# A change to a kernel

A Trainium2 kernel in raw Bass. Each change is traced through the code before it is run; then its result is given, and at the end why.

## The inputs

From the reference program:

~~~python
D_MODEL = 1024
BATCH = 1
SEQ = 256
DEPTH = 1
DEC_BATCH = 1
DEC_SEQ = 32
PAST_LEN = 512
CHUNK = 64
MIX_WIDTH = D_MODEL
GLA_HEADS = 4
GLA_VALUE_WIDTH = MIX_WIDTH // 2
GLA_KEY_WIDTH = GLA_VALUE_WIDTH // 2
GLA_HEAD_K = GLA_KEY_WIDTH // GLA_HEADS
GLA_HEAD_V = GLA_VALUE_WIDTH // GLA_HEADS
GLA_LOW_RANK = 16
GLA_GATE_NORMALIZER = 16.0
FOX_WIDTH = MIX_WIDTH - GLA_VALUE_WIDTH
FOX_HEAD_DIM = 64
FOX_HEADS = FOX_WIDTH // FOX_HEAD_DIM
FOX_Q_BLOCK = 128
IN_WIDTH = 2 * GLA_KEY_WIDTH + 2 * GLA_VALUE_WIDTH + GLA_LOW_RANK + 3 * FOX_WIDTH + FOX_HEADS
N_EXPERTS = 64
N_GROUPS = 8
TOPK_GROUPS = 4
TOP_K = 8
D_EXPERT = 256
D_SHARED = 256
ROUTED_SCALE = 2.5
EXPERT_BLOCK = 256
NORM_EPS = 1e-6
kernel_name = 'gla_fox_moe_adaln_stream_step'
_drawn_inputs = setup_inputs
def setup_inputs(seed: int = 0) -> dict:
    key = jax.random.key(seed)
    ks = jax.random.split(key, 32)
    def nrm(k, shape, s):
        return jax.random.normal(k, shape, jnp.float32) * s
    nl, d = DEPTH, D_MODEL
    return {
        'x_prompt': nrm(ks[0], (BATCH, SEQ, d), 1.0),
        'x_sample': nrm(ks[1], (DEC_BATCH, DEC_SEQ, d), 1.0),
        'state_gla': nrm(ks[2], (nl, DEC_BATCH, GLA_HEADS, GLA_HEAD_K, GLA_HEAD_V), 1.0),
        'cache_fox_k': nrm(ks[3], (nl, DEC_BATCH, PAST_LEN, FOX_HEADS, FOX_HEAD_DIM), 1.0),
        'cache_fox_v': nrm(ks[4], (nl, DEC_BATCH, PAST_LEN, FOX_HEADS, FOX_HEAD_DIM), 1.0),
        'cache_fox_logf': jax.nn.log_sigmoid(3.0 + nrm(ks[5], (nl, DEC_BATCH, PAST_LEN, FOX_HEADS), 1.0)),
        'c_prompt': nrm(ks[6], (BATCH, d), 1.0),
        'c_sample': nrm(ks[7], (DEC_BATCH, d), 1.0),
        'w_ada': nrm(ks[8], (nl, d, 6 * d), 0.5 * d ** -0.5),
        'b_ada': nrm(ks[9], (nl, 6 * d), 0.02),
        'g_norm_mix': 1.0 + nrm(ks[10], (nl, d), 0.05),
        'g_norm_ffn': 1.0 + nrm(ks[11], (nl, d), 0.05),
        'w_in': nrm(ks[12], (nl, d, IN_WIDTH), d ** -0.5),
        'w_gla_gk2': nrm(ks[13], (nl, GLA_LOW_RANK, GLA_KEY_WIDTH), GLA_LOW_RANK ** -0.5),
        'b_gla_gk': nrm(ks[14], (nl, GLA_KEY_WIDTH), 0.02),
        'g_gla_out': 1.0 + nrm(ks[15], (nl, GLA_HEAD_V), 0.05),
        'b_fox_f': jax.random.uniform(ks[16], (nl, FOX_HEADS), jnp.float32, 1.0, 5.0),
        'g_fox_out': 1.0 + nrm(ks[17], (nl, FOX_WIDTH), 0.05),
        'w_out': nrm(ks[18], (nl, MIX_WIDTH, d), MIX_WIDTH ** -0.5),
        'w_router': nrm(ks[19], (nl, d, N_EXPERTS), d ** -0.5),
        'b_router': nrm(ks[20], (nl, N_EXPERTS), 0.01),
        'w_exp_gate': nrm(ks[21], (nl, N_EXPERTS, d, D_EXPERT), d ** -0.5),
        'w_exp_up': nrm(ks[22], (nl, N_EXPERTS, d, D_EXPERT), d ** -0.5),
        'w_exp_down': nrm(ks[23], (nl, N_EXPERTS, D_EXPERT, d), D_EXPERT ** -0.5),
        'w_sh_gate': nrm(ks[24], (nl, d, D_SHARED), d ** -0.5),
        'w_sh_up': nrm(ks[25], (nl, d, D_SHARED), d ** -0.5),
        'w_sh_down': nrm(ks[26], (nl, D_SHARED, d), D_SHARED ** -0.5),
        'g_final': 1.0 + nrm(ks[27], (d,), 0.05),
    }
def setup_inputs(seed=0):
    import zlib
    import numpy as np
    out = dict(_drawn_inputs(seed))
    spreads = {}
    factors = {'cache_fox_logf': 2.96, 'b_gla_gk': 4.904, 'g_gla_out': 2.952, 'g_fox_out': 3.51}
    for name, (base, spread) in spreads.items():
        noise = np.random.default_rng([zlib.crc32(name.encode()), seed]).standard_normal(out[name].shape)
        drawn = base * np.exp(spread * noise) if base else spread * noise
        out[name] = jnp.asarray(drawn.astype(out[name].dtype))
    for name, factor in factors.items():
        out[name] = (out[name] * factor).astype(out[name].dtype)
    return out
~~~

## The kernel

This version passes the check below. Parts that the changes do not touch are left out, as marked.

~~~python
from contextlib import ExitStack
import concourse.bass as bass
from concourse import mybir
ALU = mybir.AluOpType
ACT = mybir.ActivationFunctionType
AX = mybir.AxisListType.X
F32 = mybir.dt.float32
BF16 = mybir.dt.bfloat16
I32 = mybir.dt.int32
P = 128
D = 1024
KC = D // P
NP_, NS_ = 256, 32
N = NP_ + NS_
TN = [128, 128, 32]
T0 = [0, 128, 256]
PAST = 512
GH, GK, GV = 4, 64, 128
FH, FD = 8, 64
LR = 16
E, DE = 64, 256
NG, TOPG, TOPK = 8, 4, 8
RSCALE = 2.5
EPS = 1e-6
NEG = -1e30
BLK = 64
C_GQ, C_GK, C_GV, C_GG, C_LR, C_FQ, C_FK, C_FV, C_FF = 0, 256, 512, 1024, 1536, 1552, 2064, 2576, 3088
SLOT = 2048
def layer(nc, x_prompt, x_sample, state_gla, cache_fox_k, cache_fox_v, cache_fox_logf, c_prompt, c_sample,
          w_ada, b_ada, g_norm_mix, g_norm_ffn, w_in, w_gla_gk2, b_gla_gk, g_gla_out, b_fox_f, g_fox_out,
# ... lines 31 to 33 left out
    place = {"at": nc.sbuf_base + (-nc.sbuf_base) % 64}
    def sb_at(name, shape, dt, at):
        return nc.alloc_sbuf_tensor_at(name, shape, dt, offset=at)
    def sb(name, shape, dt=F32):
        size = 2 if dt == BF16 else 4
        for s in shape[1:]:
            size *= s
        at = place["at"]
        place["at"] = at + size + (-size) % 64
        return sb_at(name, shape, dt, at)
    ident = sb("ident", [P, P])
    ones = sb("ones", [P, P])
    upper = sb("upper", [P, P])
    lower = sb("lower", [P, P])
    glamask = sb("glamask", [P, BLK])
    identb = sb("identb", [P, P], BF16)
    causal = sb("causal", [P, P], BF16)
    epst = sb("epst", [P, 1])
# ... lines 52 to 67 left out
    scT = sb("scT", [P, KC, 2])
    xT = sb("xT", [P, KC, N])
    rstdB = sb("rstdB", [P, N])
    hT = sb("hT", [P, KC, N])
    base = place["at"]
    RING = base
    NSLOT = 12
    FRONT = 6
    ring = [sb_at(f"ring{i}", [P, SLOT], F32, RING + 8192 * i) for i in range(NSLOT)]
# ... lines 77 to 119 left out
    assert place["at"] <= nc.sbuf_usable_end, (place["at"], nc.sbuf_usable_end)
    place["at"] = RING + 8192 * NSLOT
    acc = sb("acc", [P, KC, N])
    h2T = sb("h2T", [P, KC, N])
    actT = sb("actT", [P, 2, N])
    sil = sb("sil", [P, 2, N])
    wT = sb("wT", [E, N])
    wm = sb("wm", [E, N])
    sc = sb("sc", [P, 3, E])
    ch = sb("ch", [P, 3, E])
    top = sb("top", [P, NG, 8])
# ... lines 131 to 134 left out
    r_c = sb("r_c", [P, E])
    r_n = sb("r_n", [P, 1])
    wrt = sb("wrt", [P, 3, E])
    yout = sb("yout", [P, 3, D])
    sq2 = sb("sq2", [P, KC, N])
    assert place["at"] <= nc.sbuf_usable_end, (place["at"], nc.sbuf_usable_end)
    psum = nc.alloc_psum_tensor("psum", [P, 8 * 512], F32)
    bank = [psum[:, 512 * i:512 * i + 512] for i in range(8)]
    ada_d = nc.dram_tensor("ada_d", [2, 6, D], F32, kind="Internal").ap()
    crow_d = nc.dram_tensor("crow_d", [2, FH, N], F32, kind="Internal").ap()
    srow_d = nc.dram_tensor("srow_d", [FH, PAST], F32, kind="Internal").ap()
    def sem(name):
        return ctx.enter_context(nc.semaphore(name))
    s = {n: sem(n) for n in (
        "x_in c_in small_in cache_in state_in consts zeros xT_ps xT_ok sq_ok ssq_ps rstd_ok rinv_ok xn_ok sc_ok ada_ps ada_row ada_out adaT_in "
        "gain_ok hT_ok z_ps z_act z_dve narrow_ps glr_ok ff_ok lf_abs lf_ln logf_ok f_out crow_ps crow_ok crow_out rows_in ones_ok "
        "tok_ps tok_act tok_dve kv_out cK_ps cK_act cK_dve gate_ps gate_x gate_abs gate_ln cum_ok gexp_ok gprod_ok klT_ps klT_ok aT_ps aT_ok "
        "upd_ps state_ok st_out go_ps go_ok sc_ps max_ok exp_ok pT_ps pT_ok po_ps po_ok ssq_act rs_act on_ok mT_ps mT_act mT_dve "
        "mix_ps x1_ok d_chain a_chain w_used x2_sq h2n_ok h2_ok rt_ps rt_sc wrt_ok wT_ps wT_ok wm_ok gu_ps sil_ok su_ok act_ok "
        "dn_ps dn_ok fin_ok y_ps y_ok out_done").split()}
    ring_in = [sem(f"ring_in{i}") for i in range(NSLOT)]
    wa = w_ada[0].rearrange("(p k) n -> p k n", k=KC)
    wi = w_in[0].rearrange("(p k) n -> p k n", k=KC)
    wo = w_out[0].rearrange("(j p) n -> p j n", p=P)
    GROUPS = [C_GQ, C_GV, C_GG, C_FQ, C_FK, C_FV]
# ... lines 160 to 169 left out
    at, slots_of, loads, owner, waits_of, turn = 0, [], [0] * NSLOT, {}, [], []
    for n, (_, w) in enumerate(pieces):
        assert w == 1 or at % 2 == 0
        sl = [(at + i) % FRONT for i in range(w)]
# ... lines 174 to 181 left out
    NPIECE = len(pieces)
    def piece_in(eng, n):
        eng.wait_ge(ring_in[slots_of[n][0]], 16 * turn[n])
    def piece(n):
        return ring[slots_of[n][0]] if pieces[n][1] == 1 else pair[slots_of[n][0] // 2]
    SHARED = 6
# ... lines 188 to 190 left out
    PER = 4
# ... lines 192 to 207 left out
    SMALL = 16 * len(small)
    NKEY = (128, 256, PAST + NS_)
    def score(u):
        b = 4 + 2 * (u % 2)
        return psum[:, 512 * b:512 * b + 1024]
    def divide(dve, i, link):
        n = TN[i]
        dve.wait_ge(s["po_ps"], 8 * i + 8)
        link(dve.reciprocal(rinv[0:n, 8 * i:8 * i + 8], rsum[0:n, 8 * i:8 * i + 8]))
        dve.tensor_tensor(o_tok[0:n, i, 512:1024].rearrange("t (h d) -> t h d", h=FH),
                          bank[2 + i % 2][0:n, :].rearrange("t (h d) -> t h d", h=FH),
                          rinv[0:n, 8 * i:8 * i + 8].unsqueeze(2).broadcast_to([n, FH, FD]), ALU.mult).then_inc(s["po_ok"], 1)
    def update(b, c):
        w = 2 * (b // 2) % 4 + c
        return bank[2 if b == 4 else b % 2][:, GV * w:GV * w + GV]
    def inter(i, q):
        if i == 2:
            return bank[q][:, 0:256]
        return bank[6 + q][:, 256 * i:256 * i + 256]
    def silu_gate(i):
        return toks[0:TN[i], 1, i, :]
    @block.sync
    def _(sp):
        for i, (src, tn) in enumerate(((x_prompt[0, 0:128], 128), (x_prompt[0, 128:256], 128), (x_sample[0], 32))):
            sp.dma_start(x_tok[0:tn, i, :], src).then_inc(s["x_in"], 16)
        for n, (src, w) in enumerate(pieces):
            if waits_of[n] >= 0:
                sp.wait_ge(s["w_used"], waits_of[n] + 1)
            dst = piece(n)[:, :]
            if w == 2:
                dst = dst.rearrange("p (k n) -> p k n", n=src.shape[2])
            sp.dma_start(dst, src).then_inc(ring_in[slots_of[n][0]], 16)
        sp.wait_ge(s["x1_ok"], KC)
        sp.wait_ge(s["kv_out"], 96)
        sp.wait_ge(s["st_out"], 64)
        sp.wait_ge(s["f_out"], 32)
        for q, w, k in ((0, w_sh_gate, KC), (1, w_sh_up, KC), (2, w_sh_down, 2)):
            sp.dma_start(ring[SHARED + q][:, :], w[0].rearrange("(p k) n -> p (k n)", k=k)).then_inc(ring_in[SHARED + q], 16)
        def expert(u, e):
            for q, w, k in ((0, w_exp_gate, KC), (1, w_exp_up, KC), (2, w_exp_down, 2)):
                src = w[0].rearrange("e (p k) n -> e p (k n)", k=k)[bass.ds(e, 1)].rearrange("e p n -> (e p) n")
                sp.dma_start(ring[3 * u + q][:, :], src).then_inc(ring_in[3 * u + q], 16)
        for u in range(PER):
            sp.wait_ge(s["w_used"], NPIECE + (1 if u == 2 else 0))
            expert(u, u)
        with sp.Fori(1, E // PER) as it:
            for u in range(PER):
                sp.wait_ge(s["w_used"], sp.snap(it * PER + (NPIECE + 1 + u + 1 - PER)))
                expert(u, sp.snap(it * PER + u))
    @block.scalar
    def _(act):
        act.dma_start(cT[:, 0, :], c_prompt[0].rearrange("(p k) -> p k", k=KC)).then_inc(s["c_in"], 16)
# ... lines 260 to 375 left out
        for i in range(3):
            act.activation(sc[0:TN[i], i, :], bank[5][0:TN[i], E * i:E * i + E], ACT.Sigmoid).then_inc(s["rt_sc"], 1)
        act.wait_ge(s["gu_ps"], 1)
        for j in range(2):
            act.activation(sil[:, j, :], bank[j][:, 0:N], ACT.Silu).then_inc(s["sil_ok"], 1)
        with act.Fori(0, E) as e:
            act.wait_ge(s["gu_ps"], act.snap(e + 2))
            act.wait_ge(s["act_ok"], act.snap(2 * e + 2))
            for j in range(2):
                act.activation(sil[:, j, :], bank[j][:, 0:N], ACT.Silu).then_inc(s["sil_ok"], 1)
        for k in range(KC):
            act.wait_ge(s["fin_ok"], k + 1)
            act.activation(sq2[:, k, :], acc[:, k, :], ACT.Square).then_inc(s["x2_sq"], 1)
        act.wait_ge(s["ssq_ps"], 3)
        act.activation(rstdB[:, :], bank[6][:, 0:N], ACT.Sqrt, bias=epst[:, 0:1], scale=1.0 / D).then_inc(s["rstd_ok"], 1)
        for i in range(3):
# ... lines 392 to 396 left out
    def _(pool):
        z = s["zeros"]
        pool.memset(ident[:, :], 0.0).then_inc(z, 1)
        pool.memset(ssq5[:, :, :], 1.0).then_inc(z, 1)
        pool.memset(identb[:, :], 0.0).then_inc(z, 1)
        pool.memset(ones[:, :], 1.0).then_inc(z, 1)
        pool.memset(causal[:, :], 0.0).then_inc(z, 1)
        pool.memset(epst[:, :], EPS).then_inc(z, 1)
        pool.wait_ge(z, 6)
        for t in (ident, identb):
            pool.affine_select(out=t[:, :], in_=t[:, :], compare_op=ALU.not_equal, fill=1.0, base=0,
                               pattern=[[-1, P]], channel_multiplier=1).then_inc(z, 1)
        pool.affine_select(out=upper[:, :], in_=ones[:, :], compare_op=ALU.is_ge, fill=0.0, base=0,
                           pattern=[[1, P]], channel_multiplier=-1).then_inc(z, 1)
        pool.affine_select(out=lower[:, :], in_=ones[:, :], compare_op=ALU.is_gt, fill=0.0, base=0,
                           pattern=[[-1, P]], channel_multiplier=1).then_inc(z, 1)
        pool.wait_ge(z, 10)
        pool.affine_select(out=glamask[0:BLK, :], in_=ones[0:BLK, 0:BLK], compare_op=ALU.is_ge, fill=0.0, base=0,
                           pattern=[[1, BLK]], channel_multiplier=-1).then_inc(z, 1)
        pool.wait_ge(z, 11)
        pool.affine_select(out=glamask[BLK:P, :], in_=ones[BLK:P, 0:BLK], compare_op=ALU.is_ge, fill=0.0, base=0,
                           pattern=[[1, BLK]], channel_multiplier=-1).then_inc(z, 1)
        pool.wait_ge(z, 12)
        pool.affine_select(out=causal[:, :], in_=causal[:, :], compare_op=ALU.is_ge, fill=NEG, base=0,
                           pattern=[[-1, P]], channel_multiplier=1).then_inc(s["consts"], 1)
        pool.wait_ge(s["consts"], 1)
        pool.memset(qA[FD:FD + 2, :, :], 1.0).then_inc(s["ones_ok"], 1)
        pool.wait_ge(s["ones_ok"], 1)
        pool.memset(kA[FD:FD + 2, :, :], 1.0).then_inc(s["ones_ok"], 1)
        pool.wait_ge(s["ones_ok"], 2)
        pool.wait_ge(s["xT_ps"], 8)
        pool.memset(kS[FD:FD + 2, :, :], 1.0).then_inc(s["ones_ok"], 1)
        pool.wait_ge(s["ones_ok"], 3)
        pool.memset(a_t[:, :, :, :, :], 0.0).then_inc(z, 1)
        pool.wait_ge(s["logf_ok"], 1)
        pool.dma_start(f_prompt[0, 0].rearrange("(i p) h -> p i h", p=P), logf[:, 0:2, :]).then_inc(s["f_out"], 16)
        pool.dma_start(f_sample[0, 0], logf[0:NS_, 2, :]).then_inc(s["f_out"], 16)
        pool.wait_ge(s["crow_ok"], 3)
        pool.dma_start(crow_d.rearrange("a h n -> h a n"), crow[:, :, :]).then_inc(s["crow_out"], 16)
        pool.dma_start(srow_d, srow[:, :]).then_inc(s["crow_out"], 16)
        pool.wait_ge(s["crow_out"], 32)
        pool.wait_ge(s["ones_ok"], 3)
        pool.dma_start(qA[FD + 1:FD + 2, :, :], crow_d[0:1]).then_inc(s["rows_in"], 16)
        pool.dma_start(kA[FD:FD + 1, :, :], crow_d[1:2]).then_inc(s["rows_in"], 16)
        pool.dma_start(kS[FD:FD + 1, :, :], srow_d.rearrange("(o h) n -> o h n", o=1)).then_inc(s["rows_in"], 16)
        pool.wait_ge(s["state_ok"], 10)
        for c in range(2):
            pool.dma_start(st_prompt[0, 0, 2 * c:2 * c + 2].rearrange("h k v -> (h k) v"), states[:, 3, c, :]).then_inc(s["st_out"], 16)
            pool.dma_start(st_sample[0, 0, 2 * c:2 * c + 2].rearrange("h k v -> (h k) v"), states[:, 5, c, :]).then_inc(s["st_out"], 16)
        pool.wait_ge(s["tok_dve"], 9)
        for q, (kp, ks_) in enumerate(((k_prompt, k_sample), (v_prompt, v_sample))):
            for i in range(2):
                pool.dma_start(kp[0, 0, 128 * i:128 * i + 128].rearrange("t h d -> t (h d)"), toks[:, 2 + q, i, :]).then_inc(s["kv_out"], 16)
            pool.dma_start(ks_[0, 0].rearrange("t h d -> t (h d)"), toks[0:NS_, 2 + q, 2, :]).then_inc(s["kv_out"], 16)
        pool.wait_ge(s["kv_out"], 96)
        pool.wait_ge(s["st_out"], 64)
        pool.wait_ge(s["f_out"], 32)
    @block.tensor
    def _(pe):
        mm, tr = nc.tensor.matmul, nc.tensor.transpose
# ... lines 457 to 464 left out
        def sumsq(src, sem_, n0):
            for k in range(KC):
                pe.wait_ge(sem_, n0 + k + 1)
                last = mm(bank[6][:, 0:N], ones[:, :], src[:, k, :], start=k == 0, stop=k == KC - 1)
            last.then_inc(s["ssq_ps"], 1)
        sumsq(sq, s["sq_ok"], 0)
        def ada(r):
            for k in range(KC):
                n = k if r == 0 else FIRST_R1 + KC * (r - 1) + k
                piece_in(pe, n)
                for j in range(4):
                    last = mm(bank[5][32 * j:32 * j + 2, :], scT[:, k, :], piece(n)[:, 512 * j:512 * j + 512],
                              start=k == 0, stop=k == KC - 1, tile_position=(0, 32 * j))
                last.then_inc(s["w_used"], 1)
            pe.wait_ge(s["w_used"], FIRST_WIN if r == 0 else FIRST_R1 + KC * r)
            mm(bank[7][0:2, 0:2], ident[:, 0:2], ident[:, 0:2], start=True, stop=True).then_inc(s["ada_ps"], 1)
# ... lines 481 to 544 left out
        def blocks():
            for b in range(5):
                i, pb, n = b // 2, 64 * (b % 2), BLK if b < 4 else NS_
                yield b, i, pb, n
        for b, i, pb, n in blocks():
# ... lines 550 to 559 left out
        for b, i, pb, n in blocks():
# ... lines 561 to 567 left out
        for b, i, pb, n in blocks():
# ... lines 569 to 598 left out
        def transposed(u):
            i, n = u // 8, TN[u // 8]
            pe.wait_ge(s["exp_ok"], u + 1)
            if u >= 2:
                pe.wait_ge(s["pT_ok"], u - 1)
            for t in range((NKEY[i] + P - 1) // P):
                w = min(P, NKEY[i] - P * t)
                last = tr(bank[u % 2][0:w, n * t:n * t + n], prob[u % 2][0:n, P * t:P * t + w], ident[0:n, 0:n])
            last.then_inc(s["pT_ps"], 1)
# ... lines 608 to 659 left out
        def gate_up(q0):
            for j in range(2):
                for w in range(2):
                    wt = ring[q0 + w][:, :].rearrange("p (k n) -> p k n", k=KC)
                    for k in range(KC):
                        last = mm(bank[j + 2 * w][:, 0:N], wt[:, k, j::2], h2T[:, k, :], start=k == 0, stop=k == KC - 1)
            last.then_inc(s["gu_ps"], 1)
        def down(q0, wait_dn):
            wt = ring[q0 + 2][:, :].rearrange("p (j n) -> p j n", j=2)
            for k in range(KC):
                wait_dn(k)
                for j in range(2):
                    last = mm(bank[5 + k % 2][:, 0:N], wt[:, j, k::KC], actT[:, j, :], start=j == 0, stop=j == 1)
                last.then_inc(s["dn_ps"], 1)
        def used(n):
            pe.wait_ge(s["dn_ps"], n)
            mm(bank[7][0:2, 0:2], ident[:, 0:2], ident[:, 0:2], start=True, stop=True).then_inc(s["w_used"], 1)
        for q in range(3):
            pe.wait_ge(ring_in[SHARED + q], 16)
        gate_up(SHARED)
        pe.wait_ge(s["act_ok"], 2)
        pe.wait_ge(s["rt_sc"], 3)
        pe.wait_ge(s["rstd_ok"], 2)
        down(SHARED, lambda k: pe.wait_ge(s["dn_ok"], k - 1) if k >= 2 else None)
        used(KC)
        pe.wait_ge(s["wrt_ok"], 3)
        for i in range(3):
            last = tr(bank[4][0:E, T0[i]:T0[i] + TN[i]], wrt[0:TN[i], i, :], ident[0:TN[i], 0:TN[i]])
        last.then_inc(s["wT_ps"], 1)
        with pe.Fori(0, E // PER) as it:
            for u in range(PER):
                e = it * PER + u
                q0 = PER and 3 * u
                for q in range(3):
                    pe.wait_ge(ring_in[q0 + q], pe.snap(16 * it + 16 * (loads[q0 + q] + 1)))
                pe.wait_ge(s["act_ok"], pe.snap(2 * e + 2))
                gate_up(q0)
                pe.wait_ge(s["wm_ok"], pe.snap(e + 1))
                mm(bank[4][:, 0:N], ones[0:E, :], wm[:, :], start=True, stop=True).then_inc(s["su_ok"], 1)
                pe.wait_ge(s["act_ok"], pe.snap(2 * e + 4))
                down(q0, lambda k: pe.wait_ge(s["dn_ok"], pe.snap(KC * e + (KC + k - 1))))
                used(pe.snap(KC * e + 2 * KC))
        sumsq(sq2, s["x2_sq"], KC)
        for i in range(3):
            for k in range(KC):
                if i == 0 and k == 0:
                    pe.wait_ge(s["h2n_ok"], 2)
                if k % 4 == 0 and i >= 1:
                    n = 2 * (i - 1) + k // 4
# ... lines 709 to 713 left out
    def _(dve):
        chain = [0]
        def link(ins):
            chain[0] += 1
            ins.then_inc(s["d_chain"], 1)
            dve.wait_ge(s["d_chain"], chain[0])
        def over_k(ap):
            return ap.unsqueeze(1).broadcast_to([P, KC, N])
# ... lines 722 to 728 left out
        def modulation(r):
            dve.wait_ge(s["small_in"], SMALL)
            dve.wait_ge(s["adaT_in"], 96 if r else 32)
            m = adaT[:, 2 * r:2 * r + 2, :, :]
            link(dve.tensor_tensor(m, m, b_adaT[:, 2 * r:2 * r + 2, :].unsqueeze(2).broadcast_to([P, 2, 2, KC]), ALU.add))
# ... lines 734 to 801 left out
        def by_block(t, c):
            return t[:, c, 0:NP_].rearrange("p (b n) -> p b n", n=BLK)
        for c in range(2):
            def col(at):
                return g_t[:, c, at:NP_:BLK].unsqueeze(2).broadcast_to([P, 4, BLK])
            def scol(at):
                return g_t[:, c, at:at + 1].broadcast_to([P, NS_])
# ... lines 809 to 821 left out
        link(dve.tensor_copy(kl_tok[:, 0:2, :], bank[4][:, :].rearrange("p (i n) -> p i n", i=2)))
        dve.tensor_copy(kl_tok[0:NS_, 2, :], bank[5][0:NS_, 0:256]).then_inc(s["klT_ok"], 1)
        dve.wait_ge(s["aT_ps"], 1)
        dve.wait_ge(s["zeros"], 13)
        mask = glamask[:, :].bitcast(I32)
        for q in range(2):
            dve.copy_predicated(a_t[:, q, 0:2, :, :].rearrange("p i c n -> p (i c) n"), mask.unsqueeze(1).broadcast_to([P, 4, BLK]),
# ... lines 829 to 851 left out
        def maxima(u):
            i, n = u // 8, TN[u // 8]
            dve.wait_ge(s["sc_ps"], u + 1)
            dve.tensor_reduce(nmax[0:n, u:u + 1], score(u)[0:n, 0:NKEY[i]], AX, ALU.max, negate=True).then_inc(s["max_ok"], 1)
# ... lines 856 to 898 left out
        dve.tensor_tensor(h2T[:, :, :], xT[:, :, :], over_k(rstdB[:, :]), ALU.mult).then_inc(s["h2n_ok"], 1)
# ... lines 900 to 914 left out
        for i in range(3):
# ... lines 916 to 932 left out
            link(dve.reciprocal(r_n[0:n, :], r_n[0:n, :]))
            dve.tensor_scalar(wrt[0:n, i, :], wrt[0:n, i, :], r_n[0:n, 0:1], RSCALE, ALU.mult, ALU.mult).then_inc(s["wrt_ok"], 1)
        for j in range(2):
            dve.wait_ge(s["sil_ok"], j + 1)
            dve.tensor_tensor(actT[:, j, :], bank[2 + j][:, 0:N], sil[:, j, :], ALU.mult).then_inc(s["act_ok"], 1)
        for k in range(KC):
            dve.wait_ge(s["dn_ps"], k + 1)
            dve.tensor_copy(acc[:, k, :], bank[5 + k % 2][:, 0:N]).then_inc(s["dn_ok"], 1)
        dve.wait_ge(s["wT_ps"], 1)
        dve.tensor_copy(wT[:, :], bank[4][0:E, 0:N]).then_inc(s["wT_ok"], 1)
        dve.wait_ge(s["wT_ok"], 1)
        with dve.Fori(0, E) as e:
            dve.tensor_scalar(wm[:, :], wT[:, :], ident[0:E, bass.ds(e, 1)], None, ALU.mult).then_inc(s["wm_ok"], 1)
            for j in range(2):
                dve.wait_ge(s["sil_ok"], dve.snap(2 * e + (3 + j)))
                dve.tensor_tensor(actT[:, j, :], bank[2 + j][:, 0:N], sil[:, j, :], ALU.mult).then_inc(s["wT_ok"], 1)
            dve.wait_ge(s["su_ok"], dve.snap(e + 1))
            for j in range(2):
                dve.wait_ge(s["wT_ok"], dve.snap(2 * e + (2 + j)))
                dve.tensor_tensor(actT[:, j, :], bank[4][:, 0:N], actT[:, j, :], ALU.mult).then_inc(s["act_ok"], 1)
            for k in range(KC):
                dve.wait_ge(s["dn_ps"], dve.snap(KC * e + (KC + k + 1)))
                dve.wait_ge(s["dn_ok"], dve.snap(KC * e + (k + 1)))
                dve.tensor_tensor(acc[:, k, :], bank[5 + k % 2][:, 0:N], acc[:, k, :], ALU.add).then_inc(s["dn_ok"], 1)
        dve.wait_ge(s["dn_ok"], KC * (E + 1))
        for k in range(KC):
            dve.scalar_tensor_tensor(out=acc[:, k, 0:NP_], in0=acc[:, k, 0:NP_], scalar=adaT[:, 5, 0, k:k + 1],
                                     in1=xT[:, k, 0:NP_], op0=ALU.mult, op1=ALU.add)
# ... lines 961 to 975 left out
_INS = ["x_prompt", "x_sample", "state_gla", "cache_fox_k", "cache_fox_v", "cache_fox_logf", "c_prompt", "c_sample",
        "w_ada", "b_ada", "g_norm_mix", "g_norm_ffn", "w_in", "w_gla_gk2", "b_gla_gk", "g_gla_out", "b_fox_f", "g_fox_out",
        "w_out", "w_router", "b_router", "w_exp_gate", "w_exp_up", "w_exp_down", "w_sh_gate", "w_sh_up", "w_sh_down", "g_final"]
_OUTS = [(1, NP_, D), (1, NS_, D), (1, 1, GH, GK, GV), (1, 1, GH, GK, GV), (1, 1, NP_, FH, FD), (1, 1, NP_, FH, FD),
         (1, 1, NP_, FH), (1, 1, NS_, FH, FD), (1, 1, NS_, FH, FD), (1, 1, NS_, FH)]
def kernel(**inputs):
# ... lines 982 to 987 left out
    for name in _INS:
        a = _np.ascontiguousarray(inputs[name])
        arrays[f"in_{name}"] = a
        args.append(nc.dram_tensor(f"in_{name}", a.shape, _mybir.dt.from_np(a.dtype), kind="ExternalInput").ap())
    for i, shape in enumerate(_OUTS):
        args.append(nc.dram_tensor(f"out_{i}", shape, F32, kind="ExternalOutput").ap())
# ... lines 994 to 997 left out
~~~

## The check

Each version is built for the chip and then run in the instruction-level simulator with its race detector on. The run must end, and the outputs must be finite and agree with the reference within bounds. A version can fail by a data race, a semaphore race, a deadlock, NaN or inf, wrong values, a read of memory that it has not written, or a refusal by the build. The simulator fills memory that was never written with NaN and refuses most reads of bytes that still belong to an earlier tile. The race detector takes semaphore waits and drains, with what follows from them, as order. Queue order serves between TensorE's matmuls and transposes, except in the row-tile case below; on another engine it does not order a compute instruction's write after an earlier compute instruction's read, whatever the distance. It also counts as data races, when nothing orders them, two engines on one PSUM bank and 32-partition quadrant, reads included; two matmuls from different row tiles of one tiling mode into one bank and quadrant; and two Pool instructions in which different Q7 cores both read or both write the same 16 partitions, the cores being counted from each operand's start partition. A wait on an engine's compute instruction covers its earlier compute instructions. Most reads of SBUF or PSUM bytes last written under another tensor's name are refused, padding included.

## Change 1, to the kernel above

~~~diff
--- before.py
+++ after.py
@@ -6,6 +6,7 @@
 AX = mybir.AxisListType.X
 F32 = mybir.dt.float32
 BF16 = mybir.dt.bfloat16
+F32R = mybir.dt.float32r
 I32 = mybir.dt.int32
 P = 128
 D = 1024
@@ -24,6 +25,9 @@
 EPS = 1e-6
 NEG = -1e30
 BLK = 64
+CAP = 64
+MAXB = -(-N // CAP)
+PAIRS = E // 2
 C_GQ, C_GK, C_GV, C_GG, C_LR, C_FQ, C_FK, C_FV, C_FF = 0, 256, 512, 1024, 1536, 1552, 2064, 2576, 3088
 SLOT = 2048
 def layer(nc, x_prompt, x_sample, state_gla, cache_fox_k, cache_fox_v, cache_fox_logf, c_prompt, c_sample,
@@ -45,6 +49,7 @@
     ones = sb("ones", [P, P])
     upper = sb("upper", [P, P])
     lower = sb("lower", [P, P])
+    before = sb("before", [P, P])
     glamask = sb("glamask", [P, BLK])
     identb = sb("identb", [P, P], BF16)
     causal = sb("causal", [P, P], BF16)
@@ -68,6 +73,7 @@
     scT = sb("scT", [P, KC, 2])
     xT = sb("xT", [P, KC, N])
     rstdB = sb("rstdB", [P, N])
+    hT_at = place["at"]
     hT = sb("hT", [P, KC, N])
     base = place["at"]
     RING = base
@@ -120,11 +126,10 @@
     assert place["at"] <= nc.sbuf_usable_end, (place["at"], nc.sbuf_usable_end)
     place["at"] = RING + 8192 * NSLOT
     acc = sb("acc", [P, KC, N])
+    h2T_at = place["at"]
     h2T = sb("h2T", [P, KC, N])
     actT = sb("actT", [P, 2, N])
     sil = sb("sil", [P, 2, N])
-    wT = sb("wT", [E, N])
-    wm = sb("wm", [E, N])
     sc = sb("sc", [P, 3, E])
     ch = sb("ch", [P, 3, E])
     top = sb("top", [P, NG, 8])
@@ -135,9 +140,33 @@
     r_c = sb("r_c", [P, E])
     r_n = sb("r_n", [P, 1])
     wrt = sb("wrt", [P, 3, E])
-    yout = sb("yout", [P, 3, D])
-    sq2 = sb("sq2", [P, KC, N])
+    posm = sb("posm", [P, 3, E + 2])
+    w_hl = sb("w_hl", [P, 3, 2, E + 2], F32R)
+    iota = sb("iota", [P, MAXB * CAP])
+    iota_i = sb("iota_i", [P, MAXB * CAP], I32)
+    mcount = sb("mcount", [1, PAIRS])
+    nx = sb("nx", [1, PAIRS])
+    nxc = sb("nxc", [1, PAIRS])
+    table = sb("table", [1, 2 * PAIRS], I32)
+    h2hl = sb("h2hl", [P, 2, 3, KC, P], F32R)
+    yout = sb_at("yout", [P, 3, D], F32, place["at"] - 4 * 6 * D)
+    sq2 = sb_at("sq2", [P, KC, N], F32, place["at"] - 4 * 3 * D)
+    def block_buffers(tag, two, late, outs):
+        def sb_late(name, shape, o):
+            return sb(name, shape) if late is None else sb_at(name, shape, F32, late + o)
+        def sb_outs(name, o):
+            return sb(name, [P, D], F32R) if outs is None else sb_at(name, [P, D], F32R, outs + o)
+        return dict(sel=[sb(f"sel{tag}{i}", [P, 3, 2, CAP], F32R) for i in range(two)],
+                    wp=[sb(f"wp{tag}{i}", [P, 3, 2, 2], F32R) for i in range(two)],
+                    comb=[sb(f"comb{tag}{i}", [P, N], F32R) for i in range(two)],
+                    ws=sb(f"ws{tag}", [P, 1]), xg=sb_late(f"xg{tag}", [P, KC, P], 0), sl=sb_late(f"sl{tag}", [P, DE], 4096),
+                    act=sb_late(f"act{tag}", [P, DE], 5120), actT=sb_late(f"actT{tag}", [P, 2, P], 6144),
+                    yhi=sb_outs(f"yhi{tag}", 0), ylo=sb_outs(f"ylo{tag}", 4096))
+    MB = block_buffers("m", 2, None, None)
+    OB = block_buffers("o", 1, h2T_at, hT_at)
+    tick = sb("tick", [1, 1])
     assert place["at"] <= nc.sbuf_usable_end, (place["at"], nc.sbuf_usable_end)
+    expert_w = [sb_at(f"expert_w{i}", [P, 3, SLOT], F32, RING + 3 * 8192 * i) for i in range(4)]
     psum = nc.alloc_psum_tensor("psum", [P, 8 * 512], F32)
     bank = [psum[:, 512 * i:512 * i + 512] for i in range(8)]
     ada_d = nc.dram_tensor("ada_d", [2, 6, D], F32, kind="Internal").ap()
@@ -150,8 +179,11 @@
         "gain_ok hT_ok z_ps z_act z_dve narrow_ps glr_ok ff_ok lf_abs lf_ln logf_ok f_out crow_ps crow_ok crow_out rows_in ones_ok "
         "tok_ps tok_act tok_dve kv_out cK_ps cK_act cK_dve gate_ps gate_x gate_abs gate_ln cum_ok gexp_ok gprod_ok klT_ps klT_ok aT_ps aT_ok "
         "upd_ps state_ok st_out go_ps go_ok sc_ps max_ok exp_ok pT_ps pT_ok po_ps po_ok ssq_act rs_act on_ok mT_ps mT_act mT_dve "
-        "mix_ps x1_ok d_chain a_chain w_used x2_sq h2n_ok h2_ok rt_ps rt_sc wrt_ok wT_ps wT_ok wm_ok gu_ps sil_ok su_ok act_ok "
-        "dn_ps dn_ok fin_ok y_ps y_ok out_done").split()}
+        "mix_ps x1_ok d_chain a_chain w_used x2_sq h2n_ok h2_ok rt_ps rt_sc wrt_ok gu_ps sil_ok act_ok "
+        "dn_ps dn_ok h2t_ps h2hi_ok h2lo_ok pos_ps pos_ok table_ok iota_ok pair_used ca_ps ca_ok oca_ps oca_ok fin_ok y_ps y_ok out_done").split()}
+    def block_sems(tag):
+        return {n: sem(n + tag) for n in "sel ws_comb xg_ps xg gu sl act at_ps at y_ps yhi ylo comb".split()}
+    MS, OS = block_sems("_m"), block_sems("_o")
     ring_in = [sem(f"ring_in{i}") for i in range(NSLOT)]
     wa = w_ada[0].rearrange("(p k) n -> p k n", k=KC)
     wi = w_in[0].rearrange("(p k) n -> p k n", k=KC)
@@ -217,6 +249,13 @@
         dve.tensor_tensor(o_tok[0:n, i, 512:1024].rearrange("t (h d) -> t h d", h=FH),
                           bank[2 + i % 2][0:n, :].rearrange("t (h d) -> t h d", h=FH),
                           rinv[0:n, 8 * i:8 * i + 8].unsqueeze(2).broadcast_to([n, FH, FD]), ALU.mult).then_inc(s["po_ok"], 1)
+    def num(eng, v):
+        return v if isinstance(v, int) else eng.snap(v)
+    def extra_blocks(eng, b):
+        b = num(eng, b)
+        further = eng.value_load(table[0:1, bass.ds(b, 1)], min_val=0, max_val=MAXB - 1)
+        cum = eng.value_load(table[0:1, bass.ds(num(eng, b + PAIRS), 1)], min_val=0, max_val=PAIRS * (MAXB - 1))
+        return further, cum
     def update(b, c):
         w = 2 * (b // 2) % 4 + c
         return bank[2 if b == 4 else b % 2][:, GV * w:GV * w + GV]
@@ -247,13 +286,14 @@
             for q, w, k in ((0, w_exp_gate, KC), (1, w_exp_up, KC), (2, w_exp_down, 2)):
                 src = w[0].rearrange("e (p k) n -> e p (k n)", k=k)[bass.ds(e, 1)].rearrange("e p n -> (e p) n")
                 sp.dma_start(ring[3 * u + q][:, :], src).then_inc(ring_in[3 * u + q], 16)
-        for u in range(PER):
+        for u in range(4):
             sp.wait_ge(s["w_used"], NPIECE + (1 if u == 2 else 0))
             expert(u, u)
-        with sp.Fori(1, E // PER) as it:
-            for u in range(PER):
-                sp.wait_ge(s["w_used"], sp.snap(it * PER + (NPIECE + 1 + u + 1 - PER)))
-                expert(u, sp.snap(it * PER + u))
+        with sp.Fori(1, PAIRS // 2) as it:
+            for u in range(2):
+                sp.wait_ge(s["pair_used"], sp.snap(it * 2 + (u - 1)))
+                expert(2 * u, sp.snap(it * 4 + 2 * u))
+                expert(2 * u + 1, sp.snap(it * 4 + 2 * u + 1))
     @block.scalar
     def _(act):
         act.dma_start(cT[:, 0, :], c_prompt[0].rearrange("(p k) -> p k", k=KC)).then_inc(s["c_in"], 16)
@@ -378,11 +418,42 @@
         act.wait_ge(s["gu_ps"], 1)
         for j in range(2):
             act.activation(sil[:, j, :], bank[j][:, 0:N], ACT.Silu).then_inc(s["sil_ok"], 1)
-        with act.Fori(0, E) as e:
-            act.wait_ge(s["gu_ps"], act.snap(e + 2))
-            act.wait_ge(s["act_ok"], act.snap(2 * e + 2))
-            for j in range(2):
-                act.activation(sil[:, j, :], bank[j][:, 0:N], ACT.Silu).then_inc(s["sil_ok"], 1)
+        for q in range(6):
+            i = q // 2
+            act.wait_ge(s["h2t_ps"], q + 1)
+            act.copy(h2hl[0:TN[i], 0, i, 4 * (q % 2):4 * (q % 2) + 4, :], bank[4 + q % 2][0:TN[i], :].rearrange("t (k p) -> t k p", k=4)).then_inc(s["h2hi_ok"], 1)
+        act.wait_ge(s["table_ok"], 1)
+        def gathered(B, S, n):
+            act.wait_ge(S["xg_ps"], n)
+            for q in range(2):
+                last = act.copy(B["xg"][:, 4 * q:4 * q + 4, :], bank[q][:, :].rearrange("p (k n) -> p k n", k=4))
+            last.then_inc(S["xg"], 1)
+        def silu(B, S, n):
+            act.wait_ge(S["gu"], n)
+            act.activation(B["sl"][:, :], bank[3][:, 0:DE], ACT.Silu).then_inc(S["sl"], 1)
+        def hidden_T(B, S, n):
+            act.wait_ge(S["at_ps"], n)
+            act.copy(B["actT"][:, :, :], bank[2][:, 0:2 * P].rearrange("p (j n) -> p j n", j=2)).then_inc(S["at"], 1)
+        def y_high(B, S, n):
+            act.wait_ge(S["y_ps"], n)
+            act.copy(B["yhi"][:, :], psum[:, 4 * 512:6 * 512]).then_inc(S["yhi"], 1)
+        gathered(MB, MS, 1)
+        def act_pair(b):
+            further, cum = extra_blocks(act, b)
+            silu(MB, MS, num(act, b + 1))
+            gathered(MB, MS, num(act, b + 2))
+            hidden_T(MB, MS, num(act, b + 1))
+            y_high(MB, MS, num(act, b + 1))
+            with act.If(further > 0):
+                with act.Fori(0, further) as j:
+                    n = act.snap(cum + j + 1)
+                    gathered(OB, OS, n)
+                    silu(OB, OS, n)
+                    hidden_T(OB, OS, n)
+                    y_high(OB, OS, n)
+        with act.Fori(0, PAIRS // 2) as it:
+            for u in range(2):
+                act_pair(it * 2 + u)
         for k in range(KC):
             act.wait_ge(s["fin_ok"], k + 1)
             act.activation(sq2[:, k, :], acc[:, k, :], ACT.Square).then_inc(s["x2_sq"], 1)
@@ -414,9 +485,12 @@
         pool.affine_select(out=glamask[0:BLK, :], in_=ones[0:BLK, 0:BLK], compare_op=ALU.is_ge, fill=0.0, base=0,
                            pattern=[[1, BLK]], channel_multiplier=-1).then_inc(z, 1)
         pool.wait_ge(z, 11)
+        pool.affine_select(out=before[:, :], in_=ones[:, :], compare_op=ALU.is_gt, fill=0.0, base=0,
+                           pattern=[[1, P]], channel_multiplier=-1).then_inc(z, 1)
+        pool.wait_ge(z, 12)
         pool.affine_select(out=glamask[BLK:P, :], in_=ones[BLK:P, 0:BLK], compare_op=ALU.is_ge, fill=0.0, base=0,
                            pattern=[[1, BLK]], channel_multiplier=-1).then_inc(z, 1)
-        pool.wait_ge(z, 12)
+        pool.wait_ge(z, 13)
         pool.affine_select(out=causal[:, :], in_=causal[:, :], compare_op=ALU.is_ge, fill=NEG, base=0,
                            pattern=[[-1, P]], channel_multiplier=1).then_inc(s["consts"], 1)
         pool.wait_ge(s["consts"], 1)
@@ -448,7 +522,19 @@
             for i in range(2):
                 pool.dma_start(kp[0, 0, 128 * i:128 * i + 128].rearrange("t h d -> t (h d)"), toks[:, 2 + q, i, :]).then_inc(s["kv_out"], 16)
             pool.dma_start(ks_[0, 0].rearrange("t h d -> t (h d)"), toks[0:NS_, 2 + q, 2, :]).then_inc(s["kv_out"], 16)
+        pool.wait_ge(s["x1_ok"], KC)
         pool.wait_ge(s["kv_out"], 96)
+        pool.iota(iota_i[:, :], pattern=[[1, MAXB * CAP]], base=0, channel_multiplier=0).then_inc(s["iota_ok"], 1)
+        pool.wait_ge(s["iota_ok"], 1)
+        pool.tensor_copy(iota[:, :], iota_i[:, :]).then_inc(s["iota_ok"], 1)
+        pool.wait_ge(s["iota_ok"], 2)
+        pool.memset(posm[:, :, :], -1.0).then_inc(s["iota_ok"], 1)
+        pool.wait_ge(s["iota_ok"], 3)
+        pool.memset(w_hl[:, :, :, :].bitcast(F32), 0.0).then_inc(s["iota_ok"], 1)
+        pool.wait_ge(s["iota_ok"], 4)
+        pool.wait_ge(s["x2_sq"], KC)
+        pool.wait_ge(s["ssq_ps"], 2)
+        pool.memset(h2hl[:, :, 2, :, :].bitcast(F32), 0.0).then_inc(s["iota_ok"], 1)
         pool.wait_ge(s["st_out"], 64)
         pool.wait_ge(s["f_out"], 32)
     @block.tensor
@@ -671,34 +757,123 @@
                 for j in range(2):
                     last = mm(bank[5 + k % 2][:, 0:N], wt[:, j, k::KC], actT[:, j, :], start=j == 0, stop=j == 1)
                 last.then_inc(s["dn_ps"], 1)
-        def used(n):
-            pe.wait_ge(s["dn_ps"], n)
-            mm(bank[7][0:2, 0:2], ident[:, 0:2], ident[:, 0:2], start=True, stop=True).then_inc(s["w_used"], 1)
         for q in range(3):
             pe.wait_ge(ring_in[SHARED + q], 16)
         gate_up(SHARED)
+        pe.wait_ge(s["rt_sc"], 3)
+        for q in range(6):
+            i = q // 2
+            if q >= 2:
+                pe.wait_ge(s["h2lo_ok"], q - 1)
+            for k in range(4):
+                last = tr(bank[4 + q % 2][0:TN[i], P * k:P * k + P], h2T[:, 4 * (q % 2) + k, T0[i]:T0[i] + TN[i]], ident[:, :])
+            last.then_inc(s["h2t_ps"], 1)
         pe.wait_ge(s["act_ok"], 2)
-        pe.wait_ge(s["rt_sc"], 3)
         pe.wait_ge(s["rstd_ok"], 2)
+        pe.wait_ge(s["h2lo_ok"], 6)
         down(SHARED, lambda k: pe.wait_ge(s["dn_ok"], k - 1) if k >= 2 else None)
-        used(KC)
+        pe.wait_ge(s["dn_ps"], KC)
+        mm(bank[7][0:2, 0:2], ident[:, 0:2], ident[:, 0:2], start=True, stop=True).then_inc(s["w_used"], 1)
         pe.wait_ge(s["wrt_ok"], 3)
-        for i in range(3):
-            last = tr(bank[4][0:E, T0[i]:T0[i] + TN[i]], wrt[0:TN[i], i, :], ident[0:TN[i], 0:TN[i]])
-        last.then_inc(s["wT_ps"], 1)
-        with pe.Fori(0, E // PER) as it:
-            for u in range(PER):
-                e = it * PER + u
-                q0 = PER and 3 * u
-                for q in range(3):
-                    pe.wait_ge(ring_in[q0 + q], pe.snap(16 * it + 16 * (loads[q0 + q] + 1)))
-                pe.wait_ge(s["act_ok"], pe.snap(2 * e + 2))
-                gate_up(q0)
-                pe.wait_ge(s["wm_ok"], pe.snap(e + 1))
-                mm(bank[4][:, 0:N], ones[0:E, :], wm[:, :], start=True, stop=True).then_inc(s["su_ok"], 1)
-                pe.wait_ge(s["act_ok"], pe.snap(2 * e + 4))
-                down(q0, lambda k: pe.wait_ge(s["dn_ok"], pe.snap(KC * e + (KC + k - 1))))
-                used(pe.snap(KC * e + 2 * KC))
+        pb = bank[4]
+        for i in range(3):
+            n = TN[i]
+            for j in range(i):
+                mm(pb[0:n, E * i:E * i + E], ones[:, 0:n], ch[:, j, :], start=j == 0, stop=False)
+            mm(pb[0:n, E * i:E * i + E], before[0:n, 0:n], ch[0:n, i, :], start=i == 0, stop=True)
+        for i in range(3):
+            last = mm(pb[0:1, 3 * E:4 * E], ones[0:TN[i], 0:1], ch[0:TN[i], i, :], start=i == 0, stop=i == 2)
+        last.then_inc(s["pos_ps"], 1)
+        pe.wait_ge(s["dn_ok"], KC)
+        pe.wait_ge(s["iota_ok"], 5)
+        pe.wait_ge(s["table_ok"], 1)
+        def gather(B, S, n, par):
+            pe.wait_ge(S["sel"], n)
+            for k in range(KC):
+                for q in range(6):
+                    last = mm(bank[k // 4][:, P * (k % 4):P * (k % 4) + P], h2hl[:, q % 2, q // 2, k, :],
+                              B["sel"][par][:, q // 2, :, :], start=q == 0, stop=q == 5)
+            last.then_inc(S["xg_ps"], 1)
+        def slots_out(B, S, par):
+            for i in range(3):
+                tr(bank[2][:, P * i:P * i + P], B["sel"][par][:, i, :, :].bitcast(F32), ident[:, :])
+            for i in range(3):
+                last = mm(bank[2][:, 3 * P:3 * P + 4], B["sel"][par][:, i, :, :], B["wp"][par][:, i, :, :], start=i == 0, stop=i == 2)
+            last.then_inc(S["ws_comb"], 1)
+        def gate_up_pair(B, S, w0):
+            for k in range(KC):
+                for x in range(2):
+                    last = mm(bank[3][CAP * x:CAP * x + CAP, :].rearrange("p (g n) -> p g n", g=2), B["xg"][:, k, CAP * x:CAP * x + CAP],
+                              expert_w[w0 + x][:, 0:2, DE * k:DE * k + DE], start=k == 0, stop=k == KC - 1,
+                              tile_position=(0, CAP * x))
+            last.then_inc(S["gu"], 1)
+        def hidden_T(B, S):
+            for j in range(2):
+                last = tr(bank[2][:, P * j:P * j + P], B["act"][:, j::2], ident[:, :])
+            last.then_inc(S["at_ps"], 1)
+        def down_pair(B, S, w0):
+            for half in range(2):
+                for j in range(2):
+                    for x in range(2):
+                        o = D * j + 512 * half
+                        last = mm(bank[4 + half][CAP * x:CAP * x + CAP, :], B["actT"][:, j, CAP * x:CAP * x + CAP],
+                                  expert_w[w0 + x][:, 2, o:o + 512], start=j == 0, stop=j == 1, tile_position=(0, CAP * x))
+            last.then_inc(S["y_ps"], 1)
+        def combine(B, par, k):
+            mm(bank[6 + k % 2][:, 0:N], B["yhi"][:, k::KC], B["comb"][par][:, :], start=True, stop=False)
+            return mm(bank[6 + k % 2][:, 0:N], B["ylo"][:, k::KC], B["comb"][par][:, :], start=False, stop=True)
+        gather(MB, MS, 1, 0)
+        def pe_pair(b, u, first):
+            further, cum = extra_blocks(pe, b)
+            slots_out(MB, MS, u)
+            for q in range(6):
+                turn_of = pe.snap(b * 8 + (16 + 16 * loads[6 * u + q] - 8 * u)) if not isinstance(b, int) else 16 + 16 * loads[6 * u + q]
+                pe.wait_ge(ring_in[6 * u + q], turn_of)
+            pe.wait_ge(MS["xg"], num(pe, b + 1))
+            gate_up_pair(MB, MS, 2 * u)
+            gather(MB, MS, num(pe, b + 2), 1 - u)
+            pe.wait_ge(MS["act"], num(pe, b + 1))
+            pe.wait_ge(MS["comb"], num(pe, b + 1))
+            hidden_T(MB, MS)
+            if not first:
+                pe.wait_ge(MS["ylo"], num(pe, b))
+                for k in range(KC):
+                    pe.wait_ge(s["ca_ok"], num(pe, b * KC + (k - KC - 2))) if not (isinstance(b, int) and b == 1 and k < 2) else None
+                    combine(MB, 1 - u, k).then_inc(s["ca_ps"], 1)
+            pe.wait_ge(MS["at"], num(pe, b + 1))
+            down_pair(MB, MS, 2 * u)
+            with pe.If(further > 0):
+                with pe.Fori(0, further) as j:
+                    n = pe.snap(cum + j + 1)
+                    pe.wait_ge(OS["sel"], n)
+                    pe.wait_ge(MS["xg"], num(pe, b + 2))
+                    gather(OB, OS, n, 0)
+                    slots_out(OB, OS, 0)
+                    pe.wait_ge(OS["xg"], n)
+                    gate_up_pair(OB, OS, 2 * u)
+                    pe.wait_ge(OS["act"], n)
+                    pe.wait_ge(OS["comb"], n)
+                    hidden_T(OB, OS)
+                    pe.wait_ge(OS["at"], n)
+                    pe.wait_ge(MS["ylo"], num(pe, b + 1))
+                    down_pair(OB, OS, 2 * u)
+                    pe.wait_ge(OS["ylo"], n)
+                    for k in range(KC):
+                        if k >= 2:
+                            pe.wait_ge(s["oca_ok"], pe.snap((cum + j) * KC + (k - 1)))
+                        elif not (isinstance(b, int) and b == 0):
+                            pe.wait_ge(s["ca_ok"], num(pe, b * KC))
+                        combine(OB, 0, k).then_inc(s["oca_ps"], 1)
+                    pe.wait_ge(s["oca_ok"], pe.snap((cum + j) * KC + KC))
+        for u in range(2):
+            pe_pair(u, u, u == 0)
+        with pe.Fori(1, PAIRS // 2) as it:
+            for u in range(2):
+                pe_pair(it * 2 + u, u, False)
+        pe.wait_ge(MS["ylo"], PAIRS)
+        for k in range(KC):
+            pe.wait_ge(s["ca_ok"], (PAIRS - 1) * KC + k - 1)
+            combine(MB, 1, k).then_inc(s["ca_ps"], 1)
         sumsq(sq2, s["x2_sq"], KC)
         for i in range(3):
             for k in range(KC):
@@ -822,7 +997,7 @@
         link(dve.tensor_copy(kl_tok[:, 0:2, :], bank[4][:, :].rearrange("p (i n) -> p i n", i=2)))
         dve.tensor_copy(kl_tok[0:NS_, 2, :], bank[5][0:NS_, 0:256]).then_inc(s["klT_ok"], 1)
         dve.wait_ge(s["aT_ps"], 1)
-        dve.wait_ge(s["zeros"], 13)
+        dve.wait_ge(s["zeros"], 14)
         mask = glamask[:, :].bitcast(I32)
         for q in range(2):
             dve.copy_predicated(a_t[:, q, 0:2, :, :].rearrange("p i c n -> p (i c) n"), mask.unsqueeze(1).broadcast_to([P, 4, BLK]),
@@ -935,26 +1110,94 @@
         for j in range(2):
             dve.wait_ge(s["sil_ok"], j + 1)
             dve.tensor_tensor(actT[:, j, :], bank[2 + j][:, 0:N], sil[:, j, :], ALU.mult).then_inc(s["act_ok"], 1)
+        dve.wait_ge(s["iota_ok"], 5)
+        for q in range(6):
+            i, k = q // 2, 4 * (q % 2)
+            dve.wait_ge(s["h2hi_ok"], q + 1)
+            dve.tensor_tensor(h2hl[0:TN[i], 1, i, k:k + 4, :], bank[4 + q % 2][0:TN[i], :].rearrange("t (k p) -> t k p", k=4),
+                              h2hl[0:TN[i], 0, i, k:k + 4, :].bitcast(F32), ALU.subtract).then_inc(s["h2lo_ok"], 1)
         for k in range(KC):
             dve.wait_ge(s["dn_ps"], k + 1)
             dve.tensor_copy(acc[:, k, :], bank[5 + k % 2][:, 0:N]).then_inc(s["dn_ok"], 1)
-        dve.wait_ge(s["wT_ps"], 1)
-        dve.tensor_copy(wT[:, :], bank[4][0:E, 0:N]).then_inc(s["wT_ok"], 1)
-        dve.wait_ge(s["wT_ok"], 1)
-        with dve.Fori(0, E) as e:
-            dve.tensor_scalar(wm[:, :], wT[:, :], ident[0:E, bass.ds(e, 1)], None, ALU.mult).then_inc(s["wm_ok"], 1)
-            for j in range(2):
-                dve.wait_ge(s["sil_ok"], dve.snap(2 * e + (3 + j)))
-                dve.tensor_tensor(actT[:, j, :], bank[2 + j][:, 0:N], sil[:, j, :], ALU.mult).then_inc(s["wT_ok"], 1)
-            dve.wait_ge(s["su_ok"], dve.snap(e + 1))
-            for j in range(2):
-                dve.wait_ge(s["wT_ok"], dve.snap(2 * e + (2 + j)))
-                dve.tensor_tensor(actT[:, j, :], bank[4][:, 0:N], actT[:, j, :], ALU.mult).then_inc(s["act_ok"], 1)
-            for k in range(KC):
-                dve.wait_ge(s["dn_ps"], dve.snap(KC * e + (KC + k + 1)))
-                dve.wait_ge(s["dn_ok"], dve.snap(KC * e + (k + 1)))
-                dve.tensor_tensor(acc[:, k, :], bank[5 + k % 2][:, 0:N], acc[:, k, :], ALU.add).then_inc(s["dn_ok"], 1)
-        dve.wait_ge(s["dn_ok"], KC * (E + 1))
+        dve.wait_ge(s["iota_ok"], 5)
+        dve.wait_ge(s["pos_ps"], 1)
+        for i in range(3):
+            n = TN[i]
+            link(dve.scalar_tensor_tensor(out=posm[0:n, i, 0:E], in0=bank[4][0:n, E * i:E * i + E], scalar=1.0, in1=ch[0:n, i, :],
+                                          op0=ALU.add, op1=ALU.mult))
+            link(dve.tensor_scalar(posm[0:n, i, 0:E], posm[0:n, i, 0:E], 1.0, None, ALU.subtract))
+            link(dve.tensor_copy(w_hl[0:n, i, 0, 0:E], wrt[0:n, i, :]))
+            link(dve.tensor_tensor(w_hl[0:n, i, 1, 0:E], wrt[0:n, i, :], w_hl[0:n, i, 0, 0:E].bitcast(F32), ALU.subtract))
+        link(dve.tensor_reduce(mcount[:, :], bank[4][0:1, 3 * E:4 * E].rearrange("o (g m) -> o g m", m=2), AX, ALU.max))
+        link(dve.tensor_scalar(nx[:, :], mcount[:, :], float(CAP), None, ALU.is_gt))
+        for j in range(2, MAXB):
+            link(dve.scalar_tensor_tensor(out=nx[:, :], in0=mcount[:, :], scalar=float(CAP * j), in1=nx[:, :], op0=ALU.is_gt, op1=ALU.add))
+        link(dve.tensor_copy(table[:, 0:PAIRS], nx[:, :]))
+        link(dve.tensor_tensor_scan(nxc[:, :], ones[0:1, 0:PAIRS], nx[:, :], 0.0, ALU.mult, ALU.add))
+        dve.tensor_tensor(table[:, PAIRS:2 * PAIRS], nxc[:, :], nx[:, :], ALU.subtract).then_inc(s["table_ok"], 1)
+        dve.wait_ge(s["table_ok"], 1)
+        def select_slots(B, S, b, par, at):
+            e2 = num(dve, b * 2)
+            dve.tensor_tensor(B["sel"][par][:, :, :, :], iota[:, at:at + CAP].unsqueeze(1).unsqueeze(1).broadcast_to([P, 3, 2, CAP])
+                              if isinstance(at, int) else iota[:, bass.ds(at, CAP)].unsqueeze(1).unsqueeze(1).broadcast_to([P, 3, 2, CAP]),
+                              posm[:, :, bass.ds(e2, 2)].unsqueeze(3).broadcast_to([P, 3, 2, CAP]), ALU.is_equal)
+            dve.tensor_copy(B["wp"][par][:, :, :, :], w_hl[:, :, :, bass.ds(e2, 2)].bitcast(F32)).then_inc(S["sel"], 1)
+        def slot_weights(B, S, par, n):
+            dve.wait_ge(S["ws_comb"], n)
+            dve.tensor_copy(B["comb"][par][:, :], bank[2][:, 0:N])
+            for x in range(2):
+                last = dve.tensor_reduce(B["ws"][CAP * x:CAP * x + CAP, :], bank[2][CAP * x:CAP * x + CAP, 3 * P + x:3 * P + 4:2], AX, ALU.add)
+            last.then_inc(S["comb"], 1)
+        def hidden(B, S, n):
+            dve.wait_ge(S["sl"], n)
+            dve.wait_ge(S["comb"], n)
+            dve.scalar_tensor_tensor(out=B["act"][:, :], in0=bank[3][:, DE:2 * DE], scalar=B["ws"][:, 0:1], in1=B["sl"][:, :],
+                                     op0=ALU.mult, op1=ALU.mult).then_inc(S["act"], 1)
+        def y_low(B, S, n):
+            dve.wait_ge(S["yhi"], n)
+            dve.tensor_tensor(B["ylo"][:, :], psum[:, 4 * 512:6 * 512], B["yhi"][:, :].bitcast(F32), ALU.subtract).then_inc(S["ylo"], 1)
+        def add(k):
+            return dve.tensor_tensor(acc[:, k, :], bank[6 + k % 2][:, 0:N], acc[:, k, :], ALU.add)
+        dve.wait_ge(s["dn_ok"], KC)
+        select_slots(MB, MS, 0, 0, 0)
+        def dve_pair(b, u, first):
+            further, cum = extra_blocks(dve, b)
+            if not first:
+                dve.wait_ge(MS["ws_comb"], num(dve, b))
+            select_slots(MB, MS, b + 1, 1 - u, 0)
+            slot_weights(MB, MS, u, num(dve, b + 1))
+            hidden(MB, MS, num(dve, b + 1))
+            if not first:
+                for k in range(KC):
+                    dve.wait_ge(s["ca_ps"], num(dve, b * KC + (k + 1 - KC)))
+                    if not (isinstance(b, int) and b == 1):
+                        dve.wait_ge(s["ca_ok"], num(dve, b * KC + (k + 1 - 2 * KC)))
+                    add(k).then_inc(s["ca_ok"], 1)
+            y_low(MB, MS, num(dve, b + 1))
+            with dve.If(further > 0):
+                with dve.Fori(0, further) as j:
+                    n = dve.snap(cum + j + 1)
+                    select_slots(OB, OS, b, 0, dve.snap((j + 1) * CAP))
+                    slot_weights(OB, OS, 0, n)
+                    hidden(OB, OS, n)
+                    y_low(OB, OS, n)
+                    if not (isinstance(b, int) and b == 0):
+                        dve.wait_ge(s["ca_ok"], num(dve, b * KC))
+                    for k in range(KC):
+                        dve.wait_ge(s["oca_ps"], dve.snap((cum + j) * KC + (k + 1)))
+                        add(k).then_inc(s["oca_ok"], 1)
+                    dve.wait_ge(s["oca_ok"], dve.snap((cum + j) * KC + KC))
+            dve.memset(tick[:, :], 0.0).then_inc(s["pair_used"], 1)
+        for u in range(2):
+            dve_pair(u, u, u == 0)
+        with dve.Fori(1, PAIRS // 2) as it:
+            for u in range(2):
+                dve_pair(it * 2 + u, u, False)
+        for k in range(KC):
+            dve.wait_ge(s["ca_ps"], (PAIRS - 1) * KC + k + 1)
+            dve.wait_ge(s["ca_ok"], (PAIRS - 2) * KC + k + 1)
+            add(k).then_inc(s["ca_ok"], 1)
+        dve.wait_ge(s["ca_ok"], PAIRS * KC)
         for k in range(KC):
             dve.scalar_tensor_tensor(out=acc[:, k, 0:NP_], in0=acc[:, k, 0:NP_], scalar=adaT[:, 5, 0, k:k + 1],
                                      in1=xT[:, k, 0:NP_], op0=ALU.mult, op1=ALU.add)
~~~

### Trace

1. The diff, hunk by hunk.
- Constants: `F32R`, `CAP`=64, `MAXB`=ceil(288/64)=5, `PAIRS`=32.
- SBUF: `before` is added and `wT`/`wm` go. `posm`, `w_hl`, `iota`, `table`, `h2hl`, MB and OB buffers are added. `yout`/`sq2` now lie over `h2hl`, OB lies over `h2T`/`hT`, and `expert_w` lies over `ring`.
- Semaphores: `pair_used`, `ca_ps`, `ca_ok`, `oca_*`, the `h2*` set, `table_ok`, `iota_ok`, and 13 each for `_m` and `_o`.
- SP: expert loads after the first four are gated by `pair_used`.
- ACT: high-half copies, then a pair loop.
- Pool: `before`, iota, memsets; the `zeros` counts shift by one.
- PE: transposes, position matmuls, and a pair loop on banks 0-7.
- DVE: low halves, table, and a pair loop.

2. `zeros` count. Six memsets plus four selects make 10, the first glamask half 11, `before` 12, the second half 13, `a_t` 14. DVE now waits 14. This closes.

3. Overlays by size. `h2hl` is 2·3·8·128·4 = 24576 B. `yout` starts at its start and takes 12288 B; `sq2` starts 12288 B in and takes 9216 B, so they are disjoint. The middle square pass uses x2_sq, and Pool waits `ssq_ps` 2 before its memset of `h2hl`. The final `sq2` write follows `fin_ok`, hence all adds, combines and gathers. OB `late` uses 7168 of 9216 B and `outs` 8192 of 9216 B.

4. Do ACT's `h2hl[0:32, 0, 2, ...]` copies (q=4,5) race with Pool's memset of index 2? ACT waits `h2t_ps` 5. PE issued that transpose after `h2lo_ok` 3, and DVE incremented that after `dve.wait_ge(s["iota_ok"], 5)`. This closes. Pool's early memsets precede the waits on `st_out` and `f_out`; the addresses of `states` and `logf` are left out, so nothing is claimed there.

5. Position phase. `pb` is bank 4, written after `h2lo_ok` 6 and `wrt_ok` 3. Groups lie on columns 0-63, 64-127, 128-191 and 192-255, each finished before the next starts, so a later start clears only bits of finished groups. `table` holds the further blocks and their exclusive running sum, and `table_ok` orders the value loads.

6. Gather shapes. The stationary operand is `h2hl` [tokens,128], the moving one `sel` [tokens,128], and the output [p,128 slots]. Two banks hold the eight k. Rows 32-127 of the third token tile are zeroed by the memset, and `posm` is -1 there, so `sel` is 0. The last trip, b=31, selects e2=64 to 65, inside E+2=66, initialised by Pool. `sel` 33, `xg_ps` 33 and ACT's b+2=33 match.

7. Slot weights. `wp` columns are (hi,lo)×(x0,x1); DVE reduces `3 * P + x:3 * P + 4:2`, that is x and x+2. The starts at partitions 0 and 64 fit. The start-flagged matmul into bank 2 clears only bits, not the transposed data, as the Trainium skill's PSUM page states.

8. Gate/up and down. Outputs lie on partitions 0-63 and 64-127, which are column tiles with one row tile, so no row-tile conflict arises. 2·256=512 columns fill bank 3. `act[:, j::2]` gives feature 2p+j, matching `(p k)` with k=2. The values agree.

9. `expert_w` is read by PE while `expert` still fills `ring[3 * u + q]`. The addresses agree (24576 B per expert) and `ring_in` gates them: for b=2, u=0 the turn rises by 16 over b=0. Is the difference of name a refusal? No write through `expert_w` is printed. By the stated naming rule this remains an open risk at the first `gate_up_pair`; it hangs on how the simulator treats two explicitly placed names for one range.

10. Buffer reuse in the main pair. `sel[1-u]` is rewritten after `ws_comb` b, hence after its last reader. `sl` and bank 3 are closed by `MS["act"]`; `act` by the next pair's `MS["ws_comb"]`, which PE raises after its transposes of `act`; bank 2 by `MS["comb"]` and `MS["at"]`; banks 4-5 by `MS["ylo"]` b; `comb[u]` by the `ca_ps` waits of the pair before. SP's reload waits `pair_used` 2it+u-1, which for it=1, u=0 is 1. That increment follows pair 0's `y_low`, so its weights have been read.

11. Combine banks. Number the combines m = 8(b-1)+k; m uses bank 6 + m%2. The last reader of that bank is add m-2, and its completion makes `ca_ok` m-1. In `pe_pair` the wait is `b * KC + (k - KC - 2)`, which is m-2. Does that suffice?
- b=1, k=2: m=2, wait value 0, passed at once. `combine` writes bank 6, which add 0 reads.
- b=1, k=3: m=3, wait value 1: add 0 is done, but add 1, the reader of bank 7, is not covered.
- b=2, k=0: m=8, wait value 6: adds 0-5 are done, add 6 on bank 6 is not covered by this value.
- Tail: `(PAIRS - 1) * KC + k - 1` is m-1 with m=248+k, the right count. The extra-block wait `k - 1` is also right.

12. Could another wait order add 0 before combine 2? Between combines 0 and 2 PE executes only the `ca_ok` waits; `MS["ylo"]` b=1 comes from pair 0's `y_low`, before any add of pair 1. `MS["comb"]` 2 and `MS["act"]` 2 come from DVE instructions ahead of add 0 in its queue. Nothing closes it. Add 0 needs only `ca_ps` 1, so it can read bank 6 while PE runs combines 1 and 2. The PSUM page says two engines on one bank and quadrant at once raise a collision and are not arbitrated. For later pairs at k=0, `MS["ylo"]` b follows the earlier adds in DVE order and covers them, but k=2 and above stay open in every pair.

13. DVE side: acc's wait `b * KC + (k + 1 - 2 * KC)` is m-7, so add m-8 is done. The last, `ca_ok` 256, counts 31·8+8. Counts match and no deadlock appears.

14. Ranking. The `ca_ok` wait is one short, so bank 6 or 7 is rewritten with the previous add's read unordered, from pair 1, k=2; that lack of order exists on every schedule. The two-name access to the expert weights comes earlier in the program but rests on how explicitly placed aliases are tracked. The forecast is a data race on PSUM between PE's `combine` and DVE's `add`.

Verdict before the run: it fails with a data race (chance of passing: 4 in 100).

### Result

The version read memory that it had not written, or went out of bounds.

~~~text
RuntimeError: Attempt to read data for sbuf tensor expert_w0_183 (id: 140) accessed memory that's potentially conflicting with
  - ring0_78 (line 40, 
~~~

## Trying a fix

Step 9 found this: the message, cut after `ring0_78`, refuses a read through `expert_w0_183` of bytes written as `ring`. The load must write through the name PE reads. Step 11's `ca_ok` count, one short, is mended too: combine m needs m-1.

~~~diff
--- before.py
+++ after.py
@@ -286,5 +286,5 @@
             for q, w, k in ((0, w_exp_gate, KC), (1, w_exp_up, KC), (2, w_exp_down, 2)):
                 src = w[0].rearrange("e (p k) n -> e p (k n)", k=k)[bass.ds(e, 1)].rearrange("e p n -> (e p) n")
-                sp.dma_start(ring[3 * u + q][:, :], src).then_inc(ring_in[3 * u + q], 16)
+                sp.dma_start(expert_w[u][:, q, :], src).then_inc(ring_in[3 * u + q], 16)
         for u in range(4):
             sp.wait_ge(s["w_used"], NPIECE + (1 if u == 2 else 0))
@@ -839,5 +839,5 @@
                 pe.wait_ge(MS["ylo"], num(pe, b))
                 for k in range(KC):
-                    pe.wait_ge(s["ca_ok"], num(pe, b * KC + (k - KC - 2))) if not (isinstance(b, int) and b == 1 and k < 2) else None
+                    pe.wait_ge(s["ca_ok"], num(pe, b * KC + (k - KC - 1))) if not (isinstance(b, int) and b == 1 and k < 2) else None
                     combine(MB, 1 - u, k).then_inc(s["ca_ps"], 1)
             pe.wait_ge(MS["at"], num(pe, b + 1))
~~~

`expert_w[u][:, q, :]` covers exactly the bytes of `ring[3 * u + q]`, so the loads keep their addresses and counts, and the shared expert still uses `ring`. The raised count makes combine m wait for add m-2, which needs only earlier combines, so no deadlock follows. What remains is a hidden fault: Pool's early memsets over addresses from left-out lines, or another overlay in the new buffers. A pass is the likelier outcome. Chance of passing: 77 in 100.

The patched version passed the check.

The pass confirms that one name for load and read clears the refusal, and the check finds no further fault with both hunks in; the patched version was not run on a chip. The first hunk leaves addresses and order unchanged, so it changes only what the checker sees. The second cures the PSUM race, giving up only the unsafe overlap of `combine` with the add two before it, but no run tested it alone. The forecast's risk about Pool's memsets, a guess at left-out lines, did not show.

## Why change 1 failed

One rule decides the failing run, and a second bears on a fault that it did not reach. The first says that "Most reads of SBUF or PSUM bytes last written under another tensor's name are refused, padding included". Before the change, loader and PE both used `ring` for the expert weights, so it could not apply. A chip would read the same bytes either way, so on this point only the checker objects.

The second is the check's rule on two engines in one PSUM bank and quadrant. The old `down` protected its banks with a `dn_ok` wait that counted the add two before. That hazard was real, but the failing run stopped before it could be shown.

The trace in hindsight. Step 9 found the right place, then left it as "an open risk" that "hangs on how the simulator treats two explicitly placed names for one range". The stated rule makes no exception for placed tensors. The loader's unchanged `ring[3 * u + q]` and the new read through `expert_w` were both printed, so the refusal was certain.

Step 14 then ranked the PSUM race first and made it the verdict, which named the wrong failure. Even as certain, the race starts at pair 1, k=2, after pair 0's `gate_up_pair` has already read `expert_w0`.

The count in steps 11 and 12 holds, and the patched version has it right. The Trainium skill's PSUM page makes the race harmful on a chip if the two accesses overlap.

To carry over. When a change adds a second name over placed SBUF and moves the readers to it, check that the writer, here the DMA destination, moves too. Matching addresses and semaphores do not satisfy the checker's name rule.
